# A change to a kernel

A Trainium2 kernel in Tile. Each change is traced through the code before it is run; then its result is given, and at the end why.

## The inputs

From the reference program:

~~~python
D_MODEL = 1024
BATCH = 1
SEQ = 512
DEPTH = 2
DEC_BATCH = 1
DEC_SEQ = 32
PAST_LEN = 512
CHUNK = 64
N_META = 16
D_MIX = D_MODEL
HD_ATT = 64
D_ATT = D_MIX // 2
H_ATT = D_ATT // HD_ATT
IDX_HEADS = 8
IDX_DIM = 64
TOPK_MAX = 256
HD_ML = 128
D_ML = D_MIX - D_ATT
H_ML = D_ML // HD_ML
CONV_W = 4
ROPE_THETA = 10000.0
Q_BLOCK = 16
EPS = 1e-6
SPLITS = (D_ATT, D_ATT, D_ATT, D_ATT, IDX_HEADS * IDX_DIM, IDX_DIM, IDX_HEADS,
          D_ML, D_ML, D_ML, D_ML, H_ML, H_ML)
D_IN = sum(SPLITS)
kernel_name = "hybrid_dsa_mlstm_stream_step"
_drawn_inputs = setup_inputs
def setup_inputs(seed: int = 0) -> dict:
    key = jax.random.key(seed)
    ks = jax.random.split(key, 24)
    nrm = jax.random.normal
    f32 = jnp.float32
    return {
        "x_prompt": nrm(ks[0], (BATCH, SEQ, D_MODEL), f32),
        "x_sample": nrm(ks[1], (DEC_BATCH, DEC_SEQ, D_MODEL), f32),
        "cache_k": nrm(ks[2], (DEPTH, DEC_BATCH, PAST_LEN, H_ATT, HD_ATT), f32),
        "cache_v": nrm(ks[3], (DEPTH, DEC_BATCH, PAST_LEN, H_ATT, HD_ATT), f32),
        "cache_kidx": nrm(ks[4], (DEPTH, DEC_BATCH, PAST_LEN, IDX_DIM), f32),
        "state_C": 0.5 * nrm(ks[5], (DEPTH, DEC_BATCH, H_ML, HD_ML, HD_ML), f32),
        "state_n": 0.5 * nrm(ks[6], (DEPTH, DEC_BATCH, H_ML, HD_ML), f32),
        "state_m": nrm(ks[7], (DEPTH, DEC_BATCH, H_ML), f32),
        "state_conv": nrm(ks[8], (DEPTH, DEC_BATCH, CONV_W - 1, D_ML), f32),
        "meta": nrm(ks[9], (N_META, D_MODEL), f32),
        "norm_g": 1.0 + 0.02 * nrm(ks[10], (DEPTH, D_MODEL), f32),
        "w_in": nrm(ks[11], (DEPTH, D_MODEL, D_IN), f32) * D_MODEL ** -0.5,
        "q_norm_g": 1.0 + 0.02 * nrm(ks[12], (DEPTH, HD_ATT), f32),
        "k_norm_g": 1.0 + 0.02 * nrm(ks[13], (DEPTH, HD_ATT), f32),
        "conv_w": nrm(ks[14], (DEPTH, CONV_W, D_ML), f32) * CONV_W ** -0.5,
        "conv_b": 0.02 * nrm(ks[15], (DEPTH, D_ML), f32),
        "wq_m": nrm(ks[16], (DEPTH, H_ML, HD_ML, HD_ML), f32) * HD_ML ** -0.5,
        "wk_m": nrm(ks[17], (DEPTH, H_ML, HD_ML, HD_ML), f32) * HD_ML ** -0.5,
        "b_igate": 0.1 * nrm(ks[18], (DEPTH, H_ML), f32),
        "b_fgate": jnp.linspace(3.0, 6.0, H_ML, dtype=f32)[None, :] + 0.1 * nrm(ks[19], (DEPTH, H_ML), f32),
        "head_norm_g": 1.0 + 0.02 * nrm(ks[20], (DEPTH, D_ML), f32),
        "skip": 1.0 + 0.02 * nrm(ks[21], (DEPTH, D_ML), f32),
        "w_out": nrm(ks[22], (DEPTH, D_MIX, D_MODEL), f32) * D_MIX ** -0.5,
    }
def setup_inputs(seed=0):
    import zlib
    import numpy as np
    out = dict(_drawn_inputs(seed))
    spreads = {}
    factors = {'state_n': 3.348, 'q_norm_g': 8.0, 'k_norm_g': 2.743, 'head_norm_g': 8.0, 'skip': 6.807}
    for name, (base, spread) in spreads.items():
        noise = np.random.default_rng([zlib.crc32(name.encode()), seed]).standard_normal(out[name].shape)
        drawn = base * np.exp(spread * noise) if base else spread * noise
        out[name] = jnp.asarray(drawn.astype(out[name].dtype))
    for name, factor in factors.items():
        out[name] = (out[name] * factor).astype(out[name].dtype)
    return out
~~~

## The kernel

This version passes the check below. Parts that the changes do not touch are left out, as marked.

~~~python
from contextlib import ExitStack
import numpy as np
import concourse.bacc as _bacc
import concourse.bass as bass
import concourse.tile as tile
from concourse import mybir
F32 = mybir.dt.float32
F32R = mybir.dt.float32r
BF = mybir.dt.bfloat16
I32 = mybir.dt.int32
AF = mybir.ActivationFunctionType
OP = mybir.AluOpType
P = 128
DEPTH = 2
DM = 1024
KT = DM // P
NTOK = 560
NS, NMETA, SEQ, PAST = 32, 16, 512, 512
EPS = 1e-6
NEG = -3.0e38
MASKED = -1.0e30
ROWS = [P, P, P, P, NS + NMETA]
COL = [48, 176, 304, 432, 0]
ORDER = [4, 0, 1, 2, 3]
HALVES = [(0, 304, [4, 0, 1]), (304, 560, [2, 3])]
SEGS = [(0, 32), (32, 48), (48, 176), (176, 304), (304, 432), (432, 560)]
NKEYS = [144, 272, 400, 528, 560]
XKEYS = [208, 336, 464, 560]
XROWS = [P, P, P, 96]
IDX_SCALE = 64 ** -0.5 * 8 ** -0.5
def _pieces():
    r = lambda a, b: np.arange(a, b)
    ps = [("KI", np.concatenate([r(2560, 2624), np.tile(r(4684, 4688), 8), r(4680, 4684), r(2624, 2632)]))]
    f = lambda n, o: [(f"{n}{i}", r(o + P * i, o + P * i + P)) for i in range(4)]
    qi, u, q, k, om, z, g = f("I", 2048), f("U", 2632), f("Q", 0), f("K", 512), f("O", 3656), f("Z", 4168), f("G", 1536)
    t = lambda n, o: [(f"{n}0", r(o, o + 256)), (f"{n}1", r(o + 256, o + 512))]
    ps = qi[:2] + ps + qi[2:] + u + t("M", 3144) + [k[0], q[0], k[1], q[1]] + t("V", 1024)
    return ps + om + [k[2], q[2]] + z + [k[3], q[3]] + g
PIECES = _pieces()
WIDTH = {n: len(c) for n, c in PIECES}
WIDTH.update({f"Y{i}": P for i in range(8)})
WORDER = [n for n, _ in PIECES] + [f"Y{i}" for i in range(8)]
WOFF = {}
_o = 0
for _n in WORDER:
    WOFF[_n] = _o
    _o += KT * WIDTH[_n]
WTOT = _o
BUFS = {'wraw': 3,
        'whi': 5,
        'wlo': 5,
        'tok': 11,
        'at': 10,
        'h': 16,
        'm2': 9,
        'fr': 2,
        'fx': 2,
        'lg': 4,
        'gt': 3,
        'pt': 2,
        'cnp': 2,
        'sm': 6,
        'smn': 8,
        'smk': 6,
        'sta': 3,
        'pmx': 2,
        'pmt': 3,
        'm8': 7,
        'qx': 2}
PR = [{'Q': 760000,
       'n': 375000,
# ... lines 72 to 115 left out
SPARE = [(4, 7), (4, 6, 7)]
PSMODES = [{("pj",): 2, ("sc",): 2, ("tp",): 2, ("pv",): 2}, {("pj",): 2, ("sc", "tp", "pv"): 6},
           {("pj",): 3, ("sc", "tp", "pv"): 5}, {("pj",): 2, ("sc",): 2, ("tp", "pv"): 4},
           {("pj",): 2, ("sc", "pv"): 4, ("tp",): 2}, {("pj",): 3, ("sc", "pv"): 3, ("tp",): 2},
           {("pj", "sc", "tp", "pv"): 8}, {("pj",): 2, ("sc", "tp"): 4, ("pv",): 2}]
SHIFT = [{'S1': 17,
          'V0': 1,
# ... lines 123 to 217 left out
LAST = [3, 3]
OPT = {'mh0': 0,
# ... lines 220 to 251 left out
       'wlV0': 0,
       'wlV1': 0,
       'whO0': 0,
       'whO1': 0,
       'wlO0': 1,
       'wlO1': 2,
       'whZ0': 1,
       'whZ1': 1,
       'wlZ0': 0,
       'wlZ1': 0,
       'whG0': 1,
       'whG1': 1,
       'wlG0': 1,
       'wlG1': 1,
       'whY0': 0,
       'whY1': 0,
       'wlY0': 2,
       'wlY1': 1,
       'sia0': 0,
       'sia1': 0,
       'sib0': 0,
       'sib1': 0,
       'ska0': 0,
       'ska1': 0,
       'skb0': 0,
       'skb1': 0,
       'sca0': 0,
       'sca1': 0,
       'scb0': 0,
       'scb1': 0,
       'sQa0': 0,
       'sQa1': 0,
       'sQb0': 0,
       'sQb1': 0,
       'qs0': 0,
       'qs1': 0,
       'rJa0': 1,
       'rJa1': 0,
       'rJb0': 1,
       'rJb1': 1,
       'rJc0': 0,
       'rJc1': 0,
       'rIa0': 0,
       'rIa1': 0,
       'rIb0': 1,
       'rIb1': 1,
       'rIc0': 0,
       'rIc1': 0,
       'rKa0': 1,
       'rKa1': 1,
       'rKb0': 1,
       'rKb1': 0,
       'rKc0': 1,
       'rKc1': 1,
# ... lines 306 to 401 left out
STEPS = [
# ... lines 403 to 413 left out
def body(ctx, tc, nc, d):
    pool = ctx.enter_context(tc.tile_pool(name="sb", bufs=1))
    pp = ctx.enter_context(tc.tile_pool(name="ps", bufs=1, space=bass.MemoryType.PSUM))
    dr = ctx.enter_context(tc.tile_pool(name="dr", bufs=1, space=bass.MemoryType.DRAM))
    cnt = {}
    def T(tag, shape, dt=F32, name=None):
        tag = swap.get(tag, tag)
        cnt[tag] = cnt.get(tag, 0) + 1
        return pool.tile(shape, dt, tag=tag, bufs=BUFS.get(tag, 1), name=name or f"{tag}_{cnt[tag]}")
    def PS(tag, shape=(P, 512)):
        m = PSMODES[OPT["psm"]]
        tag = [t for t in m if tag in t][0]
        n = m[tag]
        tag = "".join(tag)
        cnt[tag] = cnt.get(tag, 0) + 1
        return pp.tile(list(shape), F32, tag=tag, bufs=n, name=f"{tag}_{cnt[tag]}")
    class prio:
        counters = {}
        def __init__(self, base):
            self.base = base
        def __enter__(self):
            self.saved = tc.cur_priority
            tc.cur_priority = prio.counters.get(self.base, self.base)
        def __exit__(self, *a):
            prio.counters[self.base] = tc.cur_priority
            tc.cur_priority = self.saved
            return False
    act, dve, gps, pe = nc.scalar, nc.vector, nc.gpsimd, nc.tensor
    def acopy(out, in_, scale=1.0):
        return act.activation(out, in_, AF.Copy, scale=scale)
    def E(site, l):
        return (dve, gps)[OPT[f"{site}{l}"]]
    def copy(site, l, out, in_, scale=1.0):
        o = OPT[f"{site}{l}"]
        if o == 0:
            return acopy(out, in_, scale)
        if isinstance(scale, float) and scale == 1.0:
            return (dve, gps)[o - 1].tensor_copy(out, in_)
        return (dve, gps)[o - 1].tensor_scalar(out, in_, scale, None, op0=OP.mult)
    def dma(out, in_):
        return nc.sync.dma_start(out, in_)
    def dap(t, off, ap):
        return bass.AP(tensor=t.tensor, offset=t.offset + off, ap=ap)
    def V4(t, n=P):
        return t[:, :4 * n].rearrange("p (h e) -> p h e", h=4)
    wtiles = {}
    H, HY, HC = {}, {}, {}
    swap, off = {}, [0]
    def load_piece(l, name, base=1000):
        w = WIDTH[name]
        kk = 512 // w
        his, los = [], []
        with prio(l * 1000000 + base):
            for q in range(KT // kk):
                cut = lambda t: t[:, :kk * w].rearrange("p (k e) -> p k e", k=kk)
                raw, hi, lo = cut(T("wraw", [P, 512])), cut(T("whi", [P, 512], F32R)), cut(T("wlo", [P, 512], F32R))
                dma(raw, dap(d["w"], l * P * WTOT + WOFF[name] + q * kk * w, [[WTOT, P], [w, kk], [1, w]]))
                copy("wh" + name[0], l, hi, raw)
                o = OPT[f"wl{name[0]}{l}"]
                (gps if o == 2 or (o == 1 and q % 2) else dve).tensor_tensor(lo, raw, hi.bitcast(F32), op=OP.subtract)
                his.append(hi)
                los.append(lo)
        wtiles[l, name] = his, los, kk
    def mm_tok(l, name, j, dst, rc):
        his, los, kk = wtiles[l, name]
        R, c0 = ROWS[j], COL[j]
        ps = PS("pj")
        with prio(l * 1000000 + PR[l][name[0]] + off[0]):
            for k in range(KT):
                wh, wl = his[k // kk][:, k % kk], los[k // kk][:, k % kk]
                first, last = k == 0, k == KT - 1
                if j == 4:
                    hc = HC[l][:, k]
                    pair = [(ps[:112, :256], hc, wh), (ps[:48, :256], hc[:, 0:48], wl)]
                    pair = pair if first else pair[::-1]
                    for i, (o, h, w) in enumerate(pair):
                        pe.matmul(o, h, w, start=(first and i == 0), stop=(last and i == 1))
                    continue
# ... lines 492 to 495 left out
        with prio(l * 1000000 + PR[l]["D"]):
            cut = lambda t: t if len(dst.shape) == 2 else t.rearrange("p (h e) -> p h e", h=dst.shape[1])
            if j == 4:
                acopy(dst, cut(ps[64:112, :256]))
                dve.tensor_tensor(dst, dst, cut(ps[:48, :256]), op=OP.add)
                gps.tensor_scalar(dst, dst, rc[:48, 4:5], None, op0=OP.mult)
            else:
                acopy(dst, cut(ps[:R, :256]), rc[:R, j:j + 1])
    def mm_feat(l, *names, flip=False, tags=("pj",)):
        outs = [[PS(t)[:WIDTH[n], :c1 - c0] for c0, c1, _ in HALVES] for n, t in zip(names, tags)]
        for i in range(2):
            u = 1 - i if flip else i
            for name, out in zip(names, outs):
                his, los, kk = wtiles[l, name]
                src = HY if name[0] == "Y" else H
                for o, (c0, c1, _) in zip(out, HALVES):
                    for j in range(4):
                        wh, wl = his[u][:, j], los[u][:, j]
                        hh, hl = (t[:, c0:c1] for t in src[4 * u + j])
                        pe.matmul(o, wh, hh, start=(i == 0 and j == 0), stop=False)
                        pe.matmul(o, wl, hh, start=False, stop=False)
                        pe.matmul(o, wh, hl, start=False, stop=(i == 1 and j == 3))
        return outs if len(names) > 1 else outs[0]
    def pair_split(site, l, src, hi, lo):
        copy(f"{site}a", l, hi, src)
        E(f"{site}b", l).tensor_tensor(lo, src, hi.bitcast(F32), op=OP.subtract)
    def pair_products(pss, n, q, k, cols, keys):
        for i, (a, b) in enumerate(((0, 0), (0, 1), (1, 0))):
            for s in range(2):
                o = slice(64 * s, 64 * s + 64)
                pe.matmul(pss[s][:, :n], q[a][o, cols], k[b][o, keys], start=(i == 0), stop=(i == 2))
    def rsqrt(v, n, tag, eng):
        R = v.shape[0]
        y, t = T(tag, [P, 40])[:R, :n], T(tag, [P, 40])[:R, :n]
        dve.tensor_scalar(y.bitcast(I32), v.bitcast(I32), -0.5, float(0x5F3759DF), op0=OP.mult, op1=OP.add)
        if eng is gps:
            gps.tensor_scalar(v, v, -0.5, None, op0=OP.mult)
            for _ in range(3):
                gps.tensor_tensor(t, y, y, op=OP.mult)
                gps.tensor_tensor(t, t, v, op=OP.mult)
                gps.tensor_scalar(t, t, 1.5, None, op0=OP.add)
                gps.tensor_tensor(y, t, y, op=OP.mult)
        else:
            for _ in range(3):
                dve.scalar_tensor_tensor(t, y, -0.5, v, op0=OP.mult, op1=OP.mult)
                dve.tensor_tensor(t, t, y, op=OP.mult)
                dve.scalar_tensor_tensor(y, t, 1.5, y, op0=OP.add, op1=OP.mult)
        return y
    def rope(site, l, v, n):
        rot = T("fx", [P, NTOK])[:32 * n]
        for b in range(n):
            o = b ^ 1
            dma(rot[32 * b:32 * b + 32], v[32 * o:32 * o + 32])
        E(f"r{site}a", l).tensor_tensor(rot, rot, sinT[:32 * n], op=OP.mult)
        E(f"r{site}b", l).tensor_tensor(v, v, cosT[:32 * n], op=OP.mult)
        E(f"r{site}c", l).tensor_tensor(v, v, rot, op=OP.add)
    scratch = dr.tile([DEPTH, 2, 4, NTOK], F32, name="scratch")
    xscr = dr.tile([KT, P, NTOK], F32, name="xscr")
    kscr = dr.tile([DEPTH, 4, 10, P], F32, name="kscr")
    hmscr = dr.tile([DEPTH, 4, P, NTOK], F32, name="hmscr")
    c2scr = dr.tile([DEPTH, 4, P, NTOK], F32, name="c2scr")
    def take(l, k, x, c0, c1, sums):
# ... lines 558 to 560 left out
        if l not in HC:
            HC[l] = T("hc", [P, KT, 112], F32R)
            gps.memset(HC[l][:, :, 48:64].bitcast(F32), 0.0)
        copy("ta", l, hh[:, c0:c1], x, g)
        dve.scalar_tensor_tensor(hl[:, c0:c1], x, g, hh[:, c0:c1].bitcast(F32), op0=OP.mult, op1=OP.subtract)
        with prio(l * 1000000 + PR[l]["Q"]):
            if k == 0:
# ... lines 568 to 578 left out
    def norm(sums):
        ps = PS("tp")
        for j in range(5):
            pe.matmul(ps[:, j:j + 1], sums[:, COL[j]:COL[j] + P], ones, start=True, stop=True)
# ... lines 583 to 586 left out
        for c0, c1, js in HALVES:
            ps = PS("tp")
            for j in js:
                R, o = ROWS[j], COL[j] - c0
# ... lines 591 to 593 left out
    def layer(l, x_in, sums):
        B = l * 1000000
# ... lines 596 to 611 left out
        kraw = T("fr", [P, NTOK])[0:64]
        qraw = {}
        def proj_i(p):
            qraw[p] = T("tok", [P, NTOK])
            for ps, (c0, c1, _) in zip(mm_feat(l, f"I{p}"), HALVES):
                with prio(B + PR[l]["D"]):
                    copy("ie", l, qraw[p][:, c0:c1], ps)
        with prio(B + PR[l]["I"]):
            proj_i(0)
# ... lines 621 to 623 left out
        with prio(B + PR[l]["I"]):
            for ps, (c0, c1, _) in zip(mm_feat(l, "KI"), HALVES):
                cs = slice(c0, c1)
                with prio(B + PR[l]["D"]):
                    dve.tensor_tensor(kraw[:, cs], ps[0:64], rrow[0:64, cs], op=OP.mult)
# ... lines 629 to 635 left out
            proj_i(3)
        kip = [T("at", [P, NTOK], F32R) for _ in range(2)]
        kis = [T("at", [P, NTOK], F32R) for _ in range(2)]
        with prio(B + PR[l]["J"]):
            cki = T("lg", [P, NTOK])[0:64, 0:512]
            dma(cki, d["ckiT"][l])
            rope("J", l, kraw, 2)
            dma(d["kidx_out"][l], kraw)
            for a, b, src in ((kip, slice(0, NTOK), kraw), (kis, slice(16, 528), cki)):
                hi, lo = a[0][:, b], a[1][:, b]
                for i, o in enumerate((slice(0, 64), slice(64, 128))):
                    copy(f"ka{i}", l, hi[o], src)
                    E(f"kb{i}", l).tensor_tensor(lo[o], src, hi[0:64].bitcast(F32), op=OP.subtract)
            for a, b in zip(kis, kip):
                gps.tensor_copy(a[:, 0:16], b[:, 32:48])
                gps.tensor_copy(a[:, 528:560], b[:, 0:32])
            psw = PS("tp")
            for x in range(4):
                for o, c, m in [(0, 112 + P * x, P)] if x < 3 else [(0, 496, 64), (64, 496, 64)]:
# ... lines 655 to 661 left out
            pw = psw[:, 0:48].rearrange("p (x e) -> p x e", e=12)
            dve.tensor_copy(wx[:, 0:3], pw[:, 0:3, 4:12])
            for s in range(2):
                o = slice(64 * s, 64 * s + 64)
                dve.tensor_copy(wx[o, 3, 0:4], pw[o, 3, 4:12].rearrange("p (a s) -> p s a", s=2)[:, s])
            wsel = T("wsel", [P, 2, 32])
            for g in range(2):
                dve.tensor_scalar(wsel[:, g], blk4, psw[:, 48 + g:49 + g], None, op0=OP.mult)
            qs = T("at", [P, NTOK], F32R)
        score = [T(f"score{x}", [P, (208, 336, NTOK, NTOK)[x]])[:, :XKEYS[x]] for x in range(4)]
        last = {}
        def index_pair(p):
            qt = [T("at", [P, NTOK], F32R) for _ in range(2)]
            qx = T("qx", [P, P], F32R)
            if p == 0:
                last[0] = T("wk", [P, NTOK])
            with prio(B + PR[l]["R"] + off[0]):
                rope("I", l, qraw[p], 4)
                pair_split("si", l, qraw[p], *qt)
                for s in range(2):
                    o = 64 * p + 32 * s
                    for t in range(2):
                        src, dst = qt[t][64 * s:64 * s + 64], slice(64 * t, 64 * t + 64)
                        copy("qs", l, qs[dst, o:o + 32], src[:, 0:32])
                        copy("qx", l, qx[dst, 64 * s:64 * s + 64], src[:, 496:560])
            with prio(B + PR[l]["X"] + off[0]):
                for x in (3, 0, 1, 2):
                    S = min(XKEYS[x], 528)
                    heads = 1 if x == 3 else 2
                    r = [T("lg", [P, NTOK]) for _ in range(heads)]
                    c = 112 + P * x
                    for a, b in [(0, S)] if S <= 512 else [(0, S // 2), (S // 2, S)]:
                        n = max(b - a, 256)
                        pss = [PS("pv" if s else "sc") for s in range(heads)]
                        keys = slice(32 + a, 32 + a + n)
                        if x == 3:
                            for t in range(2):
                                pe.matmul(pss[0][:, :n], qx, kip[t][:, keys], start=(t == 0), stop=(t == 1))
                        else:
                            pair_products(pss, n, qt, kip, slice(c, c + P), keys)
                        for s, ps in enumerate(pss):
                            if OPT[f"xr{x}{s}{l}"]:
                                dve.tensor_scalar(r[s][:, a:b], ps[:, :b - a], IDX_SCALE, 0.0, op0=OP.mult, op1=OP.max)
                            else:
                                act.activation(r[s][:, a:b], ps[:, :b - a], AF.Relu, scale=IDX_SCALE)
                    for s in range(heads):
                        w = wx[:, x, p:p + 1] if x == 3 else wx[:, x, 2 * p + s:2 * p + s + 1]
                        o = (last[0] if x == 3 else score[x])[:, :S]
                        if p == 0 and s == 0:
                            dve.tensor_scalar(o, r[s][:, :S], w, None, op0=OP.mult)
                        else:
                            dve.scalar_tensor_tensor(o, r[s][:, :S], w, o, op0=OP.mult, op1=OP.add)
                if p == 3:
                    o = score[3][0:64, 0:528]
                    acopy(o, last[0][64:128, 0:528])
                    E("xs", l).tensor_tensor(o, o, last[0][0:64, 0:528], op=OP.add)
        def index_sample():
            with prio(B + PR[l]["N"] + off[0]):
                r = [T("lg", [P, NTOK]) for _ in range(2)]
                for a, b in ((0, 280), (280, 560)):
                    for g in range(2):
                        ps = PS("pv" if g else "sc")
                        for t in range(2):
                            pe.matmul(ps[:, :280], qs[:, P * g:P * g + P], kis[t][:, a:b], start=(t == 0), stop=(t == 1))
                        act.activation(r[g][:, a:b], ps[:, :280], AF.Relu, scale=IDX_SCALE)
                    ps = PS("tp")
                    for g in range(2):
                        pe.matmul(ps[:32, :280], wsel[:, g], r[g][:, a:b], start=(g == 0), stop=(g == 1))
# ... lines 730 to 742 left out
        def top(x):
            with prio(B + PR[l]["T"] + off[0]):
                R, S = XROWS[x], XKEYS[x]
# ... lines 746 to 749 left out
                wk = T("wk", [P, NTOK])
                src = score[x][:R]
                for _ in range(16):
                    m8 = T("m8", [P, 8])
                    dve.max(m8[:R], src)
                    dve.match_replace(out=wk[:R, :S], in_to_replace=m8[:R], in_values=src, imm_value=NEG)
                    src = wk[:R, :S]
                if x == 3:
                    m8 = T("m8", [P, 8])
# ... lines 759 to 772 left out
        def gates():
            with prio(B + PR[l]["E"] + off[0]):
# ... lines 775 to 777 left out
                act.activation(ga, ga, AF.Ln, bias=1.0)
                dve.scalar_tensor_tensor(lf, lf, 0.0, ga, op0=OP.min, op1=OP.subtract)
                bcum, mt = T("m2", [P, NTOK])[0:4], T("m2", [P, NTOK])[0:4]
                for a, b in SEGS:
# ... lines 782 to 785 left out
                dma(d["prompt_m"][l], mt[:, 559:560])
                qt = T("lg", [P, NTOK])
                gps.memset(qt, 0.0)
                dve.tensor_tensor(qt[0:4], ig, bcum, op=OP.subtract)
                bm = T("m2", [P, NTOK])[0:4]
                dve.tensor_tensor(bm, bcum, mt, op=OP.subtract)
                dma(scratch[l, 0], bm)
                ib = T("m2", [P, NTOK])[0:4]
                for a, b in SEGS:
                    mprev = smi if a == 0 else 0.0 if a == 32 else mt[:, a - 1:a]
                    dve.tensor_scalar(ib[:, a:b], bm[:, a:b], mprev, None, op0=OP.add)
                    dve.tensor_scalar(qt[32:36, a:b], qt[0:4, a:b], bm[:, b - 1:b], None, op0=OP.add)
                dve.tensor_scalar(qt[64:68], mt, -1.0, None, op0=OP.mult)
                act.activation(ib, ib, AF.Exp)
# ... lines 800 to 841 left out
        def proj_m(c):
            load_piece(l, f"M{c}")
            for j in ORDER:
                if c == 0:
                    v1[j] = T("v4" if j == 4 else "tok", [P, NTOK])[:, :516].rearrange("p (h e) -> p h e", e=129)
                    gps.memset(v1[j][:, :, 128:129], 1.0)
                mm_tok(l, f"M{c}", j, v1[j][:ROWS[j], 2 * c:2 * c + 2, 0:128], rc)
# ... lines 849 to 882 left out
        def ml_mid(j, cn, ei, qm, kw, pm):
            R = ROWS[j]
            first = cns if j == 4 else cn
            num = T("m2", [P, NTOK])[:, :516].rearrange("p (h e) -> p h e", e=129)
            for g in range(2):
                ps = PS("pv").rearrange("p (h e) -> p h e", e=256)
                for i in range(2):
                    h = 2 * g + i
                    pe.matmul(ps[:R, i, 0:129], pm[:R, h, :R], v1[j][:R, h, :], start=True, stop=False)
                    pe.matmul(ps[:R, i, 0:129], qm[:, h, :R], first[:, h, :], start=False, stop=True)
                copy("mn", l, num[:R, 2 * g:2 * g + 2, :], ps[:R, :, 0:129])
            segs = [(0, 32, cns), (32, 48, None)] if j == 4 else [(0, P, cn)]
            for a, b, old in segs:
                new = old if (j == 4 and a == 0) else T("cnp", [P, 4, 129])
                for g in range(2):
                    ps = PS("pv").rearrange("p (h e) -> p h e", e=256)
                    for i in range(2):
                        h = 2 * g + i
# ... lines 901 to 915 left out
        def ml_back(j, num):
# ... lines 917 to 932 left out
            for h in range(4):
                copy("mr", l, num[:R, h, 0:128], num[:R, h, 0:128], rr[:, h:h + 1])
            ps = V4(PS("tp"))
            for h in range(4):
                pe.transpose(ps[:, h, :R], num[:R, h, 0:128], ident[:R, :R])
# ... lines 938 to 942 left out
            dma(hmscr[l].rearrange("h p t -> p h t")[:, :, c0:c0 + R], hm)
        qq, kk, ks = {}, {}, {}
        ssq = T("ssq", [P, 4, 5, 2])
        def qk(n, p):
            load_piece(l, f"{n}{p}")
            g0 = 28 if n == "Q" else 29
            raw = T("fr", [P, NTOK])
            sq = T("lg", [P, NTOK])
            with prio(B + PR[l]["K"] + off[0]):
                for ps, (c0, c1, _) in zip(mm_feat(l, f"{n}{p}"), HALVES):
                    with prio(B + PR[l]["D"]):
                        act.activation(raw[:, c0:c1], ps, AF.Copy, scale=sml[:, g0:g0 + 1])
                        act.activation(sq[:, c0:c1], ps, AF.Square)
                rope(n, l, raw, 4)
                ps = PS("tp")
                for j in range(5):
                    pe.matmul(ps[:, 2 * j:2 * j + 2], sq[:, COL[j]:COL[j] + P], blk, start=True, stop=True)
                nprio = prio(B + PR[l]["n"] + off[0])
                nprio.__enter__()
                ss = T("smk", [P, 40])[:, :10]
                r10 = rc[:, :, None].to_broadcast([P, 5, 2])
                js = lambda t: t.rearrange("p (j s) -> p j s", s=2)
                dve.scalar_tensor_tensor(js(ss), js(ps[:, :10]), 1.0 / 64, r10, op0=OP.mult, op1=OP.mult)
                gps.tensor_tensor(js(ss), js(ss), r10, op=OP.mult)
                gps.tensor_scalar(ss, ss, EPS, None, op0=OP.add)
                rs = rsqrt(ss, 10, "smk", E(f"w{n}", l))
                gps.tensor_tensor(js(rs), js(rs), r10, op=OP.mult)
                if n == "Q":
                    gps.tensor_scalar(ssq[:, p].rearrange("p a b -> p (a b)"), rs, 0.125, None, op0=OP.mult)
                nprio.__exit__()
                if n == "Q":
                    qq[p] = [T("at", [P, NTOK], F32R) for _ in range(2)]
                    pair_split("sQ", l, raw, *qq[p])
                    return
                ps = PS("tp")
                pe.matmul(ps[:10, :P], rs, ident, start=True, stop=True)
                rows, rb = T("rows", [10, P]), T("fx", [P, NTOK])
                copy("kr", l, rows, ps[:10, :P])
                dma(kscr[l, p], rows)
                off1 = (4 * l + p) * 10 * P
                for s in range(2):
                    o = slice(64 * s, 64 * s + 64)
                    dma(rb[o, 48:560].rearrange("p (j t) -> p j t", t=P),
                        dap(kscr, off1 + s * P, [[0, 64], [2 * P, 4], [1, P]]))
                    dma(rb[o, 0:48], dap(kscr, off1 + (8 + s) * P, [[0, 64], [1, 48]]))
                E("km", l).tensor_tensor(raw, raw, rb, op=OP.mult)
                dma(d["k_out"][l, p], raw)
                kk[p] = [T("at", [P, NTOK], F32R) for _ in range(2)]
                pair_split("sk", l, raw, *kk[p])
                ck = T("fx", [P, NTOK])[:, :512]
                dma(ck, d["ckT"][l, p])
                ks[p] = [T("at", [P, NTOK], F32R) for _ in range(2)]
                pair_split("sc", l, ck, *[t[:, 48:560] for t in ks[p]])
                for a, b in zip(ks[p], kk[p]):
                    copy("kc", l, a[:, 0:48], b[:, 0:48])
        fr, nums, state = {}, {}, {}
        def front(j):
            with prio(B + PR[l]["F"] + off[0]):
                fr[j] = ml_front(j)
        def mid(j):
            with prio(B + PR[l]["C"] + off[0]):
                nums[j], state[0] = ml_mid(j, state.get(0), *fr.pop(j))
        def back(j):
            with prio(B + PR[l]["B"] + off[0]):
                ml_back(j, nums.pop(j))
        vt = {}
        attn = T("ca", [P, 4, NTOK])
        def proj_v(c):
            load_piece(l, f"V{c}")
            for j in ORDER:
                if c == 0:
                    vt[j] = T("v4" if j == 4 else "tok", [P, NTOK])[:, :512]
                    if j == 4:
                        gps.memset(vt[4][64:128], 0.0)
                mm_tok(l, f"V{c}", j, vt[j][:ROWS[j], 256 * c:256 * c + 256], rc)
            if c == 1:
                with prio(B + PR[l]["V"] + off[0]):
                    cut = lambda t, s: t.rearrange("p (a s e) -> p s a e", a=4, s=2)[:, s]
                    for s in range(2):
                        acopy(cut(vt[4][64 + 32 * s:80 + 32 * s], s), cut(vt[4][32:48], s))
                    for j in ORDER:
                        dma(d["v_out"][l, COL[j]:COL[j] + ROWS[j]], vt[j][:ROWS[j]])
        def attend_last(p):
            S = NTOK
            with prio(B + PR[l]["A"] + off[0]):
                cv = V4(T("cc", [P, 516]))
                dma(cv, d["cv"][l].rearrange("(b p) e -> p b e", p=P)[:, :, p * P:p * P + P])
                for z, q in zip(qz, qq[p]):
                    for s in range(2):
                        o = slice(64 * s, 64 * s + 64)
                        copy("qc", l, z[o, 64 * s:64 * s + 48], q[o, 0:48])
                lg, st = T("lg", [P, NTOK]), T("sta", [P, 8])
                for i, (a, b) in enumerate(((0, 280), (280, 560))):
                    ps = PS("sc")
                    for n, (x, y) in enumerate(((0, 0), (0, 1), (1, 0))):
                        pe.matmul(ps[:, :280], qz[x], ks[p][y][:, a:b], start=(n == 0), stop=(n == 2))
                    dve.tensor_tensor_reduce(out=lg[:, a:b], in0=ps[:, :280], in1=mb[4][:, a:b], scale=1.0, scalar=NEG,
                                             op0=OP.add, op1=OP.max, accum_out=st[:, i:i + 1])
                qs = st[:, 5:6]
                for s in range(2):
                    gps.tensor_copy(st[64 * s:64 * s + 64, 5:6], ssq[0:64, p, 4, s:s + 1])
                dve.tensor_tensor(st[:, 0:1], st[:, 0:1], st[:, 1:2], op=OP.max)
                dve.scalar_tensor_tensor(st[:, 2:3], st[:, 0:1], -1.0, qs, op0=OP.mult, op1=OP.mult)
                act.activation(lg, lg, AF.Exp, bias=st[:, 2:3], scale=qs, accum_out=st[:, 3:4])
                dve.reciprocal(st[:, 4:5], st[:, 3:4])
                copy("an", l, lg, lg, st[:, 4:5])
                ps, pl = PS("tp"), PS("tp")
                for i in range(4):
                    pe.transpose(ps[:, i * P:i * P + P], lg[:, 48 + i * P:48 + (i + 1) * P], ident)
                pe.transpose(pl[:48, 0:P], lg[:, 0:48], ident)
                pt, ptl = T("pt", [P, 512]), T("pmt", [112, P])
                copy("ap0", l, pt, ps)
                copy("aq", l, ptl[:48], pl[:48, 0:P])
                pv = PS("pv")
                for i in range(5):
                    for s in range(2):
                        o, q = pv[64 * s:64 * s + 64, 0:48], 64 * s
                        if i < 4:
                            pe.matmul(o, cv[:, i, q:q + 64], pt[:, i * P + q:i * P + q + 48], start=(i == 0), stop=False)
                        else:
                            pe.matmul(o, vt[4][:48, p * P + q:p * P + q + 64], ptl[:48, q:q + 48], start=False, stop=True)
                copy("ao", l, attn[:, p, 0:48], pv[:, 0:48])
        def attend(p, j):
            if j == 4:
                return attend_last(p)
            with prio(B + PR[l]["A"] + off[0]):
                R, S, c0 = ROWS[j], NKEYS[j], COL[j]
                segs = [(0, S)] if S <= 512 else [(0, S // 2), (S // 2, S)]
                lgs = [T("lg", [P, NTOK]) for _ in range(2)]
                sts = [T("sta", [P, 8]) for _ in range(2)]
                for i, (a, b) in enumerate(segs):
                    n = max(b - a, 256)
                    pss = [PS("sc") for _ in range(2)]
                    pair_products(pss, n, qq[p], kk[p], slice(c0, c0 + R), slice(32 + a, 32 + a + n))
                    for s, ps in enumerate(pss):
                        dve.tensor_tensor_reduce(out=lgs[s][:R, a:b], in0=ps[:R, :b - a], in1=mb[j][:R, a:b],
                                                 scale=1.0, scalar=NEG, op0=OP.add, op1=OP.max,
                                                 accum_out=sts[s][:R, i:i + 1])
                for s in range(2):
                    st, lg = sts[s], lgs[s]
                    mx = st[:R, 0:1]
                    if len(segs) == 2:
                        dve.tensor_tensor(mx, mx, st[:R, 1:2], op=OP.max)
                    qs = ssq[:R, p, j, s:s + 1]
                    dve.scalar_tensor_tensor(st[:R, 2:3], mx, -1.0, qs, op0=OP.mult, op1=OP.mult)
                    act.activation(lg[:R, :S], lg[:R, :S], AF.Exp, bias=st[:R, 2:3], scale=qs,
                                   accum_out=st[:R, 3:4])
                    dve.reciprocal(st[:R, 4:5], st[:R, 3:4])
                pv = PS("pv")
                o = [pv[64 * s:64 * s + 64, 0:R] for s in range(2)]
                pts = []
                pmx = T("pmx", [P, 112])
                gps.memset(pmx, 0.0)
                for s in range(2):
                    lg, ri = lgs[s], sts[s][:, 4:5]
                    copy("am", l, pmx[:, 64 + 32 * s:80 + 32 * s], lg[:, 0:16], ri)
                    copy(f"an{s}", l, lg[:, 16:S], lg[:, 16:S], ri)
                    ps = PS("tp")
                    for i in range(j + 1):
                        pe.transpose(ps[:, i * P:(i + 1) * P], lg[:, 16 + i * P:16 + (i + 1) * P], ident)
                    pt = T("pt", [P, 512])
                    copy(f"ap{s}", l, pt[:, 0:(j + 1) * P], ps[:, 0:(j + 1) * P])
                    pts.append(pt)
                ps = PS("tp")
                pe.transpose(ps[:112, :P], pmx, ident)
                pmt = T("pmt", [112, P])
                copy("aq", l, pmt, ps[:112, :P])
                for i in range(j + 1):
                    for s in range(2):
                        hs = slice(64 * (2 * p + s), 64 * (2 * p + s) + 64)
                        pe.matmul(o[s], vt[i][:, hs], pts[s][:, i * P:(i + 1) * P], start=(i == 0), stop=False)
                pe.matmul(pv[:, 0:R], vt[4][64:112, p * P:p * P + P], pmt[64:112], start=False, stop=True)
                copy("ao", l, attn[:, p, c0:c0 + R], pv[:, 0:R])
        hmx, nxt = {}, {}
        def gate_o(m):
            load_piece(l, f"O{m}")
            with prio(B + PR[l]["O"] + off[0]):
                t = T("gt", [P, 566])
                for ps, (c0, c1, _) in zip(mm_feat(l, f"O{m}"), HALVES):
                    with prio(B + PR[l]["D"]):
                        dve.tensor_tensor(t[:, c0:c1], ps, rrow[:, c0:c1], op=OP.mult)
# ... lines 1124 to 1132 left out
        def cuts(m):
            return [(0, NTOK)] if m != LAST[l] else [c[:2] for c in HALVES]
        def gate_z(n, m):
            load_piece(l, f"{n}{m}")
            with prio(B + PR[l][n] + off[0]):
                t, z = T("gt", [P, 566])[:, :NTOK], T("gt", [P, 566])[:, :NTOK]
                for ps, (c0, c1, _) in zip(mm_feat(l, f"{n}{m}"), HALVES):
                    with prio(B + PR[l]["D"]):
                        dve.tensor_tensor(z[:, c0:c1], ps, rrow[:, c0:c1], op=OP.mult)
# ... lines 1142 to 1147 left out
        def split(m):
            with prio(B + PR[l]["S"] + off[0]):
                v = attn[:, m] if m < 4 else hmx[m - 4]
                HY[m] = tuple(T("m2", [P, NTOK], F32R) for _ in range(2)) if m in SPARE[l] else H[m]
                for c0, c1 in cuts(m):
                    hh, hl = (t[:, c0:c1] for t in HY[m])
                    copy(f"sp{m // 4}", l, hh, v[:, c0:c1])
                    E(f"sq{m // 4}", l).tensor_tensor(hl, v[:, c0:c1], hh.bitcast(F32), op=OP.subtract)
        def out(m):
            if m == 0 and l + 1 < DEPTH:
                nxt["sums"] = T("fx", [P, NTOK])
                for k in range(KT):
                    t = "at" if k < 5 else "tok"
                    H[l + 1, k] = T(t, [P, NTOK], F32R), T(t, [P, NTOK], F32R)
            if m == 1:
                return
            ms = (0, 1) if m == 0 else (m,)
            for m in ms:
                load_piece(l, f"Y{m}")
            dst = d["y_out"] if l == DEPTH - 1 else xscr
            with prio(B + PR[l]["Y"] + off[0]):
                outs = mm_feat(l, *(f"Y{m}" for m in ms), flip=True, tags=("pj", "pv"))
                for m, out in zip(ms, outs if len(ms) > 1 else [outs]):
                    y, xr = T("m2", [P, NTOK]), T("fr", [P, NTOK])
                    dma(xr, x_in[m])
# ... lines 1173 to 1178 left out
        FIXED = dict(N=index_sample, E=gates)
# ... lines 1180 to 1203 left out
        for i, (c0, c1, _) in enumerate(HALVES):
# ... lines 1205 to 1215 left out
        for c0, c1, _ in HALVES:
# ... lines 1217 to 1248 left out
def _layout(i):
    f = {k: np.asarray(v) for k, v in i.items()}
    w = []
    for n, cols in PIECES:
# ... lines 1253 to 1256 left out
    pair = lambda a: np.tile(a, (1, 2))[:, :, None]
# ... lines 1258 to 1277 left out
OUTS = dict(y_out=(KT, P, NTOK), k_out=(DEPTH, 4, P, NTOK), v_out=(DEPTH, NTOK, 512), kidx_out=(DEPTH, 64, NTOK),
# ... lines 1279 to 1281 left out
    def state(n):
        cn = o[n + "_cn"]
        return (cn[:, :, :, :P].transpose(0, 2, 1, 3)[:, None], cn[:, :, :, P].transpose(0, 2, 1)[:, None],
                o[n + "_m"].reshape(DEPTH, 1, 4), o[n + "_conv"].transpose(0, 3, 2, 1).reshape(DEPTH, 1, 3, 512))
# ... lines 1286 to 1288 left out
    def kv(s):
        t = k[:, s].shape[1]
        return k[:, s].reshape(DEPTH, 1, t, 8, 64), v[:, s].reshape(DEPTH, 1, t, 8, 64), ki[:, s].reshape(DEPTH, 1, t, 64)
    r = (y[NS + NMETA:][None], y[:NS][None], *kv(slice(NS, NTOK)), *state("prompt"), *kv(slice(0, NS)), *state("sample"))
    return tuple(np.ascontiguousarray(a) for a in r)
def kernel(**inputs):
    arrays = _layout(inputs)
    nc = _bacc.Bacc("TRN2", target_bir_lowering=False, num_devices=1)
    d = {n: nc.dram_tensor(n, a.shape, mybir.dt.from_np(a.dtype), kind="ExternalInput").ap() for n, a in arrays.items()}
    for n, s in OUTS.items():
        d[n] = nc.dram_tensor(n, s, F32, kind="ExternalOutput").ap()
# ... lines 1300 to 1307 left out
~~~

## The check

Each version is built for the chip and then run in the instruction-level simulator with its race detector on. The run must end, and the outputs must be finite and agree with the reference within bounds. A version can fail by a data race, a semaphore race, a deadlock, NaN or inf, wrong values, a read of memory that it has not written, or a refusal by the build. The simulator fills memory that was never written with NaN and refuses most reads of bytes that still belong to an earlier tile. Tile gives a tile its slot at its first write; tiles of one tag take their slots in the order in which the code first writes them, while other ready work may be reordered; a deadlock over slots is found when the kernel is built. The race detector takes semaphore waits and drains, with what follows from them, as order. Queue order serves between TensorE's matmuls and transposes, except in the row-tile case below; on another engine it does not order a compute instruction's write after an earlier compute instruction's read, whatever the distance. It also counts as data races, when nothing orders them, two engines on one PSUM bank and 32-partition quadrant, reads included; two matmuls from different row tiles of one tiling mode into one bank and quadrant; and two Pool instructions in which different Q7 cores both read or both write the same 16 partitions, the cores being counted from each operand's start partition. A wait on an engine's compute instruction covers its earlier compute instructions. Most reads of SBUF or PSUM bytes last written under another tensor's name are refused, padding included.

## Change 1, to the kernel above

~~~diff
--- before.py
+++ after.py
@@ -50,7 +50,7 @@
         'whi': 5,
         'wlo': 5,
         'tok': 11,
-        'at': 10,
+        'at': 11,
         'h': 16,
         'm2': 9,
         'fr': 2,
@@ -267,24 +267,34 @@
        'whY1': 0,
        'wlY0': 2,
        'wlY1': 1,
-       'sia0': 0,
-       'sia1': 0,
-       'sib0': 0,
-       'sib1': 0,
-       'ska0': 0,
-       'ska1': 0,
-       'skb0': 0,
-       'skb1': 0,
        'sca0': 0,
        'sca1': 0,
        'scb0': 0,
        'scb1': 0,
-       'sQa0': 0,
-       'sQa1': 0,
-       'sQb0': 0,
-       'sQb1': 0,
-       'qs0': 0,
-       'qs1': 0,
+       'sia00': 0,
+       'sQa00': 0,
+       'ska00': 0,
+       'sib00': 0,
+       'sQb00': 0,
+       'skb00': 0,
+       'sia10': 0,
+       'sQa10': 0,
+       'ska10': 0,
+       'sib10': 0,
+       'sQb10': 0,
+       'skb10': 0,
+       'sia01': 0,
+       'sQa01': 0,
+       'ska01': 0,
+       'sib01': 0,
+       'sQb01': 0,
+       'skb01': 0,
+       'sia11': 0,
+       'sQa11': 0,
+       'ska11': 1,
+       'sib11': 0,
+       'sQb11': 0,
+       'skb11': 1,
        'rJa0': 1,
        'rJa1': 0,
        'rJb0': 1,
@@ -519,11 +529,18 @@
     def pair_split(site, l, src, hi, lo):
         copy(f"{site}a", l, hi, src)
         E(f"{site}b", l).tensor_tensor(lo, src, hi.bitcast(F32), op=OP.subtract)
-    def pair_products(pss, n, q, k, cols, keys):
-        for i, (a, b) in enumerate(((0, 0), (0, 1), (1, 0))):
-            for s in range(2):
-                o = slice(64 * s, 64 * s + 64)
-                pe.matmul(pss[s][:, :n], q[a][o, cols], k[b][o, keys], start=(i == 0), stop=(i == 2))
+    def stack_split(site, l, src, dst):
+        for s in range(2):
+            own, oth = slice(64 * s, 64 * s + 64), slice(64 - 64 * s, 128 - 64 * s)
+            copy(f"{site}a{s}", l, dst[s][own], src[own])
+            E(f"{site}b{s}", l).tensor_tensor(dst[s][oth], src[own], dst[s][own].bitcast(F32), op=OP.subtract)
+    def dup_split(site, l, src, hi, lo, c0):
+        for s in range(2):
+            own, oth = slice(64 * s, 64 * s + 64), slice(64 - 64 * s, 128 - 64 * s)
+            copy(f"{site}a{s}", l, hi[s][own], src[own])
+            E(f"{site}b{s}", l).tensor_tensor(lo[s][own], src[own], hi[s][own].bitcast(F32), op=OP.subtract)
+            for t in (hi[s], lo[s]):
+                dma(t[oth, c0:], t[own, c0:])
     def rsqrt(v, n, tag, eng):
         R = v.shape[0]
         y, t = T(tag, [P, 40])[:R, :n], T(tag, [P, 40])[:R, :n]
@@ -677,13 +694,11 @@
                 last[0] = T("wk", [P, NTOK])
             with prio(B + PR[l]["R"] + off[0]):
                 rope("I", l, qraw[p], 4)
-                pair_split("si", l, qraw[p], *qt)
+                stack_split("si", l, qraw[p], qt)
                 for s in range(2):
                     o = 64 * p + 32 * s
-                    for t in range(2):
-                        src, dst = qt[t][64 * s:64 * s + 64], slice(64 * t, 64 * t + 64)
-                        copy("qs", l, qs[dst, o:o + 32], src[:, 0:32])
-                        copy("qx", l, qx[dst, 64 * s:64 * s + 64], src[:, 496:560])
+                    gps.tensor_copy(qs[:, o:o + 32], qt[s][:, 0:32])
+                    copy("qx", l, qx[:, 64 * s:64 * s + 64], qt[s][:, 496:560])
             with prio(B + PR[l]["X"] + off[0]):
                 for x in (3, 0, 1, 2):
                     S = min(XKEYS[x], 528)
@@ -692,14 +707,11 @@
                     c = 112 + P * x
                     for a, b in [(0, S)] if S <= 512 else [(0, S // 2), (S // 2, S)]:
                         n = max(b - a, 256)
-                        pss = [PS("pv" if s else "sc") for s in range(heads)]
-                        keys = slice(32 + a, 32 + a + n)
-                        if x == 3:
+                        for s in range(heads):
+                            q = qx if x == 3 else qt[s][:, c:c + P]
+                            ps = PS("pv" if s else "sc")
                             for t in range(2):
-                                pe.matmul(pss[0][:, :n], qx, kip[t][:, keys], start=(t == 0), stop=(t == 1))
-                        else:
-                            pair_products(pss, n, qt, kip, slice(c, c + P), keys)
-                        for s, ps in enumerate(pss):
+                                pe.matmul(ps[:, :n], q, kip[t][:, 32 + a:32 + a + n], start=(t == 0), stop=(t == 1))
                             if OPT[f"xr{x}{s}{l}"]:
                                 dve.tensor_scalar(r[s][:, a:b], ps[:, :b - a], IDX_SCALE, 0.0, op0=OP.mult, op1=OP.max)
                             else:
@@ -971,8 +983,8 @@
                     gps.tensor_scalar(ssq[:, p].rearrange("p a b -> p (a b)"), rs, 0.125, None, op0=OP.mult)
                 nprio.__exit__()
                 if n == "Q":
-                    qq[p] = [T("at", [P, NTOK], F32R) for _ in range(2)]
-                    pair_split("sQ", l, raw, *qq[p])
+                    qq[p] = [[T("at", [P, NTOK], F32R) for _ in range(2)] for _ in range(2)]
+                    dup_split("sQ", l, raw, *qq[p], 48)
                     return
                 ps = PS("tp")
                 pe.matmul(ps[:10, :P], rs, ident, start=True, stop=True)
@@ -988,13 +1000,15 @@
                 E("km", l).tensor_tensor(raw, raw, rb, op=OP.mult)
                 dma(d["k_out"][l, p], raw)
                 kk[p] = [T("at", [P, NTOK], F32R) for _ in range(2)]
-                pair_split("sk", l, raw, *kk[p])
+                stack_split("sk", l, raw, kk[p])
                 ck = T("fx", [P, NTOK])[:, :512]
                 dma(ck, d["ckT"][l, p])
                 ks[p] = [T("at", [P, NTOK], F32R) for _ in range(2)]
                 pair_split("sc", l, ck, *[t[:, 48:560] for t in ks[p]])
-                for a, b in zip(ks[p], kk[p]):
-                    copy("kc", l, a[:, 0:48], b[:, 0:48])
+                for s in range(2):
+                    own, oth = slice(64 * s, 64 * s + 64), slice(64 - 64 * s, 128 - 64 * s)
+                    copy("kc", l, ks[p][0][own, 0:48], kk[p][s][own, 0:48])
+                    copy("kc", l, ks[p][1][own, 0:48], kk[p][s][oth, 0:48])
         fr, nums, state = {}, {}, {}
         def front(j):
             with prio(B + PR[l]["F"] + off[0]):
@@ -1030,7 +1044,7 @@
                 for z, q in zip(qz, qq[p]):
                     for s in range(2):
                         o = slice(64 * s, 64 * s + 64)
-                        copy("qc", l, z[o, 64 * s:64 * s + 48], q[o, 0:48])
+                        copy("qc", l, z[o, 64 * s:64 * s + 48], q[s][o, 0:48])
                 lg, st = T("lg", [P, NTOK]), T("sta", [P, 8])
                 for i, (a, b) in enumerate(((0, 280), (280, 560))):
                     ps = PS("sc")
@@ -1072,9 +1086,11 @@
                 sts = [T("sta", [P, 8]) for _ in range(2)]
                 for i, (a, b) in enumerate(segs):
                     n = max(b - a, 256)
-                    pss = [PS("sc") for _ in range(2)]
-                    pair_products(pss, n, qq[p], kk[p], slice(c0, c0 + R), slice(32 + a, 32 + a + n))
-                    for s, ps in enumerate(pss):
+                    for s in range(2):
+                        ps = PS("sc")
+                        for t in range(2):
+                            pe.matmul(ps[:R, :n], qq[p][t][s][:, c0:c0 + R], kk[p][s][:, 32 + a:32 + a + n],
+                                      start=(t == 0), stop=(t == 1))
                         dve.tensor_tensor_reduce(out=lgs[s][:R, a:b], in0=ps[:R, :b - a], in1=mb[j][:R, a:b],
                                                  scale=1.0, scalar=NEG, op0=OP.add, op1=OP.max,
                                                  accum_out=sts[s][:R, i:i + 1])
~~~

### Trace

1. The diff in order.
   - `BUFS['at']` goes from 10 to 11 slots of [128, 560] fp32, 2240 bytes more per partition.
   - In `OPT`, the keys `sia/sib/ska/skb/sQa/sQb` gain a digit for the half. `qs0/qs1` go away, and `ska11` and `skb11` are 1.
   - `pair_products` is removed. `stack_split` and `dup_split` are added, and `dup_split` holds a new `dma`.
   - `index_pair` builds `qt[s]` with `stack_split`, copies `qs` on Pool and `qx` over 128 partitions, and runs K=128 matmuls into "sc" and "pv".
   - In `qk`, Q takes four "at" tiles through `dup_split`, K takes two through `stack_split`, and the `kc` copies go by halves.
   - `attend_last` reads `q[s][o, 0:48]`.
   - `attend` runs two K=128 matmuls per head into "sc".

2. Does every new `OPT` name exist? `copy(f"{site}a{s}", l, ...)` looks up `f"{site}{l}"`, so site "si", s=0, l=0 gives `sia00`, and s=1, l=0 gives `sia10`. The list has 00, 10, 01 and 11 for si, sQ and sk, in both a and b. `pair_split("sc", ...)` still finds `sca0` to `scb1`. The value 1 in `ska11` selects `dve.tensor_copy`, and in `skb11` it selects `gps`. No printed use of `copy("qs", ...)` is left. The names resolve.

3. Index algebra. For s=0, `stack_split` writes hi of head 0 to `dst[0][0:64]` and lo to `dst[0][64:128]`. For s=1, hi goes to 64:128 and lo to 0:64. `kip[0]` holds the key's hi in both halves and `kip[1]` its lo in both, as the loop over `(slice(0, 64), slice(64, 128))` writes them. The product of `qt[s]` with `kip[0]` is therefore hi·khi + lo·khi, and with `kip[1]` it is hi·klo + lo·klo. The old code lacked only lo·lo. Swapped halves for s=1 do no harm in `qs` and `qx`, because `kis` and `kip` are the same in both halves. With x=3, `heads` is 1 and `q = qx`; in every other case c is 112, 240 or 368. The values agree.

4. Operands of the crossed subtraction. For s=1 the inputs are `src[64:128]` and `dst[1][64:128]`, and the output is `dst[1][0:64]`. Both inputs start in one quadrant, so the Vector hang described in the Trainium skill's Vector engine page has no instruction of the needed kind here. `dst[s][own]` is written by the copy just before, and Tile orders that write ahead of the read. On Pool (`skb11`) the reads start at 64 and the write at 0. Could its reads of `raw` meet a Pool read from start 0, such as one in `rope`? `E("km", l)` writes `raw` in between, and the split depends on that write. The engine behind `km` is on an unseen line, so this stays at a small doubt.

5. Attention algebra. `qq[p]` is now `[hi tiles, lo tiles]`, each with one tile per head. `attend` takes `qq[p][0][s]`, with hi in both halves, against `kk[p][s]`, with khi in its own half and klo in the other. That gives hi·khi + hi·klo, and t=1 adds the lo terms. The first trip, j=0, has c0=48, R=128, S=144, n=256 and keys 32 to 288. At j=3 the segments are 264 wide, with keys 32 to 296 and 296 to 560. All of these lie inside 560.

6. Are the other halves of `qq` written in all columns that are read? The DMA in `dup_split` covers `c0:` with c0=48, and `attend` starts at 48, 176, 304 or 432. `attend_last` reads columns 0:48 only from `q[s][o]` with o the own half, which the copy (hi) and the subtraction (lo) wrote. No unwritten byte is read. `ks[p][0][own]` takes hi from `kk[p][s][own]`, and `ks[p][1][own]` takes lo from the other half, which matches the `(0,0),(0,1),(1,0)` loop in `attend_last`.

7. Is the new DMA legal? The lines are
   `for t in (hi[s], lo[s]): dma(t[oth, c0:], t[own, c0:])`
   and `dma` is `nc.sync.dma_start(out, in_)`. The tiles come from `T("at", [P, NTOK], F32R)`, so source and destination are both float32r, with no `bitcast(F32)` on either side. The Trainium skill's page "DMA: Bandwidth & Descriptors" puts casting DMAs on the GpSimd software path alone. It adds that a float32r source is read as float32, so a float32r destination always counts as a cast, and that the limit is enforced at build time. The SP queue is a hardware path. Equal dtypes on the two sides do not help, since the source becomes float32 while the destination stays float32r.

8. Does a printed DMA of the passing code already do this? `load_piece` loads `raw`, which is F32. `rope` moves `rot` and `v`, from "fx", "fr" and "tok" with the default F32. `rb`, `ck`, `cv`, `xr`, `bm` and `rows` are F32 too. The F32R tiles (`whi`, `wlo`, "at", "hc", "qx" and others) are filled by engine instructions in every printed line. The new lines are thus the first visible DMAs with a float32r destination, and nothing in the passing version shows that the builder accepts one.

9. How often is it met? `qk("Q", p)` calls `dup_split("sQ", l, raw, *qq[p], 48)`, whose first `dma` is issued for s=0 on `hi[0]`, from partitions 0:64 to 64:128. No option guards it. It is reached in tracing as soon as the first Q piece is emitted, on any schedule.

10. Slots. Q now holds four "at" tiles per p where it held two, K and `ks` hold two each, and `index_pair` and `out` share the tag. Whether 11 slots suffice depends on the order in `STEPS`, which is left out, so no cycle can be claimed. The space total cannot be formed and the growth is 2240 bytes. Such a deadlock would be found in scheduling, after the instruction calls.

11. PSUM in the new loops. Each `ps` gets one start and one stop over K=128, from partition 0, so no row tiles share a bank. The readers follow by dependency.

12. Weighing. The algebra, coverage and names hold. The Pool read in step 4 and the slots in step 10 are only possibilities. The float32r destination on the SP queue is certain on every path and is met first, while the instructions are built. The forecast is a refusal by the build.

Verdict before the run: the build refuses it (chance of passing: 6 in 100).

### Result

The version was refused by the build.

~~~text
ValueError: only gpsimd can initiate dmas that cast (dtypes that differ, or float32r to float32r), but attempted to cast in_=AP(tensor=Tile(name='at_18_2095', shape=VecI64([128, 560]), dtype=dt.float32r, base_partition=0, manual_sbuf_range=None, manual_base_name=None, donated_from=None), offset=48, ap=[[560, 64], [1, 512]], const_val=None, runtime_checks=(), dep_tracking_offset=None) to out=AP(tensor=Tile(name='at_18_2095', shape=VecI64([128, 560]), dtype=dt.float32r, base_partition=0, manual_sbuf_range=None, manual_base_name=None, donated_from=None), offset=35888, ap=[[560, 64], [1, 512]], const_val=None, runtime_checks=(), dep_tracking_offset=None)
  line 1202, in layer: qk(n, *a)
  line 987, in qk: dup_split("sQ", l, raw, *qq[p], 48)
  line 543, in dup_split: dma(t[oth, c0:], t[own, c0:])
  line 464, in dma: return nc.sync.dma_start(out, in_)
~~~

## Why change 1 failed

Another version passed the same check. Against the failing version:

~~~diff
--- before.py
+++ after.py
@@ -540,7 +540,7 @@
             copy(f"{site}a{s}", l, hi[s][own], src[own])
             E(f"{site}b{s}", l).tensor_tensor(lo[s][own], src[own], hi[s][own].bitcast(F32), op=OP.subtract)
             for t in (hi[s], lo[s]):
-                dma(t[oth, c0:], t[own, c0:])
+                dma(t[oth, c0:].bitcast(F32), t[own, c0:].bitcast(F32))
     def rsqrt(v, n, tag, eng):
         R = v.shape[0]
         y, t = T(tag, [P, 40])[:R, :n], T(tag, [P, 40])[:R, :n]
~~~

The refusal comes from `dma(t[oth, c0:], t[own, c0:])` in `dup_split`. `qk` calls it with `dup_split("sQ", l, raw, *qq[p], 48)`, and the tiles of `qq[p]` are made by `T("at", [P, NTOK], F32R)`. Both ends of the copy are therefore float32r, while `dma` is `nc.sync.dma_start`.

The message gives the rule: only gpsimd may start a DMA that casts, and float32r to float32r counts as one. The Trainium skill's DMA page gives the reason: a float32r source is read as float32, so a float32r destination always casts, and casting is tied to the GpSimd path at build time.

The access patterns in the message fit the first trip, s=0. The source has offset 48 and pattern [[560, 64], [1, 512]], which is partitions 0 to 63, columns 48 to 559. The destination offset is 64·560 + 48 = 35888, which is partition 64.

In the repair both ends carry `.bitcast(F32)`, so the dtypes match as plain float32 and no conversion is asked for. The halves in `own` were already written as float32r by `copy` and the subtraction, so the same bits are duplicated. That cures the fault, rather than hiding it.

The printed DMAs of the earlier kernel touch float32 tiles, so the rule had not applied there.

On a chip. The build refuses this version, so no program exists and nothing reaches a chip.

The trace in hindsight. The forecast was right. Step 7 decided it: it took the dtype of the tiles from `T("at", [P, NTOK], F32R)`, the queue from `nc.sync.dma_start`, and joined them by the rule that a float32r destination always casts. Step 9 named the very instruction, from partitions 0:64 to 64:128, which the offsets 48 and 35888 confirm. The repaired version keeps 11 "at" slots and the Pool subtraction of `skb11`, and it passes, so the doubts of steps 10 and 4 did not come about in the build or simulator. Step 4 rested on an unseen option for `km` and step 10 on the left-out `STEPS`.

To carry over. When a change adds a DMA on the SP or ACT queue between on-chip tiles, check the dtype of both ends: float32r to float32r counts as a cast and is refused there, while a float32 bitcast on both ends is a plain copy.
